# A change to a kernel

A Trainium2 kernel in Tile. Each change is traced through the code before it is run; then its result is given, and at the end why.

## The inputs

From the reference program:

~~~python
D_MODEL = 1024
BATCH = 1
SEQ = 256
DEPTH = 2
PLE_DIM = 256
N_HEADS = 16
HEAD_DIM = 64
ATT_DIM = N_HEADS * HEAD_DIM
NSA_KV_HEADS = 4
NSA_KV_DIM = NSA_KV_HEADS * HEAD_DIM
CMP_BLOCK = 32
CMP_STRIDE = 16
CMP_HIDDEN = 256
SEL_BLOCK = 64
SEL_TOPN = 16
WINDOW = 512
NSA_Q_BLOCK = 64
NSA_PROJ = ATT_DIM + 6 * NSA_KV_DIM + 3 * N_HEADS
MOBA_KV_HEADS = 4
MOBA_KV_DIM = MOBA_KV_HEADS * HEAD_DIM
MOBA_BLOCK = 256
MOBA_TOPK = 3
MOBA_Q_BLOCK = 16
N_GROUPS = 4
EXPERTS_PER_GROUP = 8
N_EXPERTS = N_GROUPS * EXPERTS_PER_GROUP
TOPK_IN_GROUP = 2
D_EXPERT = 128
NORM_EPS = 1e-6
FORCED_SCORE = 1e9
DEPTH_2 = 4
N_MIXERS = 3
N_SUB = 3
D_FF = 2816
MACARON_W = 0.5
N_A = (DEPTH_2 + 2) // 3
N_B = (DEPTH_2 + 1) // 3
N_C = DEPTH_2 // 3
N_A_VRES = max(N_A - 1, 0)
RW_HEAD = 64
RW_HEADS = D_MODEL // RW_HEAD
RW_DECAY_LORA = max(32, int(round(1.8 * D_MODEL ** 0.5 / 32)) * 32)
RW_AAA_LORA = max(32, int(round(1.8 * D_MODEL ** 0.5 / 32)) * 32)
RW_GN_EPS = 64e-5
MB_GROUPS = 8
def setup_inputs(seed=0):
    out = dict(first_inputs(seed))
    for name, value in second_inputs(seed + 1).items():
        if name != "x":
            out[name + "_2"] = value
    return out
def setup_inputs(seed=0):
    import zlib
    import numpy as np
    out = dict(_drawn_inputs(seed))
    spreads = {}
    factors = {'a_ck_pos': 3.877,
     'k_norm_shared': 2.956,
     'b_q_norm': 2.739,
     'moe_b_expert': 2.916,
     'rw_w1_2': 8.0,
     'rw_w2_2': 8.0,
     'rw_a0_2': 8.0,
     'rw_k_k_2': 4.356,
     'rw_k_a_2': 4.149,
     'rw_ln_w_2': 7.653,
     'rw_ln_b_2': 8.0,
     'rw_v0_2': 8.0,
     'rw_v1_2': 3.424,
     'rw_v2_2': 3.397,
     'mb_conv_b_2': 8.0,
     'mb_D_2': 5.038,
     'mb_norm_g_2': 5.744,
     'sw_q_norm_2': 8.0,
     'sw_k_norm_2': 8.0,
     'sw_sinks_2': 200.0}
    for name, (base, spread) in spreads.items():
        noise = np.random.default_rng([zlib.crc32(name.encode()), seed]).standard_normal(out[name].shape)
        drawn = base * np.exp(spread * noise) if base else spread * noise
        out[name] = jnp.asarray(drawn.astype(out[name].dtype))
    for name, factor in factors.items():
        out[name] = (out[name] * factor).astype(out[name].dtype)
    return out
~~~

## The kernel

This version passes the check below. Parts that the changes do not touch are left out, as marked.

~~~python
import numpy as np
from contextlib import ExitStack
import concourse.bass as bass
import concourse.bacc as bacc
import concourse.tile as tile
from concourse import mybir
from concourse.bass_utils import run_bass_kernel_spmd
FT = mybir.dt.float32
I32 = mybir.dt.int32
FR = mybir.dt.float32r
AF = mybir.ActivationFunctionType
OP = mybir.AluOpType
AX = mybir.AxisListType
PSUM = bass.MemoryType.PSUM
DRAM = bass.MemoryType.DRAM
D, S, FF = 1024, 256, 2816
# ... lines 17 to 63 left out
VC, NV = vec_layout()
# ... lines 65 to 69 left out
    two = lambda v: np.concatenate([v, v]).reshape(128, 1)
# ... lines 71 to 105 left out
def _consts():
# ... lines 107 to 112 left out
    hs = np.zeros((128, 30), np.float32)
# ... lines 114 to 129 left out
CC, NCST = {}, 0
# ... lines 131 to 133 left out
def _alibi():
# ... lines 135 to 142 left out
    cb = np.full((2, 128, 16, 32), -1e30, np.float32)
# ... lines 144 to 149 left out
def prepare(x):
    x = {k: np.asarray(v) for k, v in x.items()}
    A = {}
# ... lines 153 to 164 left out
    for c in ("k", "v"):
        A[f"c{c}1"] = np.ascontiguousarray(x[f"a_c{c}_w1"][0].reshape(2, 8, 128, 256).transpose(0, 2, 1, 3)).reshape(2, 128, 2048)
        w2 = x[f"a_c{c}_w2"][0]
        if c == "k":
            w2 = np.concatenate([w2, w2], 1)
# ... lines 170 to 181 left out
    A["adaw"] = np.ascontiguousarray(x["ada_w_2"].reshape(4, D, 36, 2, 128).transpose(0, 2, 4, 3, 1)).reshape(4, 36, 128, 2048)
# ... lines 183 to 188 left out
    for j in range(2):
        A[f"l1a{j}"] = _tiles(l1[j][:, :128], 128)[0]
        A[f"l1b{j}"] = _tiles(l1[j][:, 128:], l1[j].shape[1] - 128)[0]
        w2 = [_pad_rows(x["rw_w2_2"][j], 0, 128), _pad_rows(x["rw_a2_2"][j], 64, 128),
              x["rw_g2_2"][j, :128], _pad_rows(x["rw_g2_2"][j, 128:], 0, 128)]
        if j:
            w2.append(_pad_rows(x["rw_v2_2"][0], 32, 128))
        A[f"l2{j}"] = np.ascontiguousarray(np.stack(w2))
# ... lines 197 to 210 left out
class Kern:
    def __init__(self, tc, A, out, ctx, nd=44, ns=10):
        self.tc, self.nc, self.A, self.out = tc, tc.nc, A, out
# ... lines 214 to 222 left out
        self.pt = ep(name="pt", bufs=2, space=PSUM)
# ... lines 224 to 237 left out
        cc = lambda n: self.cst[:, CC[n][0]:CC[n][0] + CC[n][1]]
        self.cc = cc
        self.ident, self.ones = cc("ident"), cc("ones")
# ... lines 241 to 244 left out
        self.gap, self.nready = 0, 2
# ... lines 246 to 251 left out
        self.eps, self.junk = (self.cp.tile([128, 1], FT, name=n) for n in ("eps", "junk"))
        nc.vector.memset(self.eps, EPS)
# ... lines 254 to 257 left out
        self.bg, self.ready, self.rate, self.arate, self.acc, self.since, self.ahead, self.spare = [], [], 0.0, 0.0, 0.0, 0, False, True
        self.mod, self.after, self.nx = {}, [], []
        self.nst, self.begin = 8, False
    def v(self, name, k=0, n=1):
        return self.vec[:, VC[name] + k:VC[name] + k + n]
    def hsel(self, t):
        return self.cc("hsel")[:, 14 - 2 * t:30 - 2 * t]
    def d(self, name, dt=FT):
        return self.dp.tile([128, 516], dt, name=name, tag="d")[:, :512]
    def t2(self, name, dt=FT):
        return self.tp.tile([128, 512], dt, name=name, tag="t2")
# ... lines 269 to 272 left out
    def ps(self, name="ps"):
        return self.pp.tile([128, 512], FT, name=name, tag="ps")
    def ptile(self, name="pt"):
        return self.pt.tile([128, 512], FT, name=name, tag="pt")
    def otile(self, name="po"):
        return self.po.tile([128, 512], FT, name=name, tag="po")
    def mm(self, out, lhsT, rhs, start=True, stop=True):
        self.nc.tensor.matmul(out, lhsT, rhs, start=start, stop=stop)
    def raw(self, ap, n):
        r = self.buffer()
        self.nc.sync.dma_start(r[:, :n], ap)
        return r
    def buffer(self, first=False):
        if first:
            return self.rawp.tile([128, 2048], FT, name="raw", tag="raw")
        self.turn += 1
        if self.ahead and self.turn % 2:
            return self.big("raw")
        return self.rawp.tile([128, 2048], FT, name="raw", tag="raw")
    def wtile(self, ap, n, k):
        r = self.raw(ap, n) if ap is not None else self.first
        H = self.hp.tile([128, 2048], FR, name="wH", tag="wH")
        L = self.hp.tile([128, 2048], FR, name="wL", tag="wL")
        cuts = lambda c: [(a, min(n, a + c)) for a in range(0, n, c)]
        parts = lambda c: cuts((k + c - 1) // c * (n // k))
# ... lines 298 to 304 stand in the diff
        if self.skip:
            self.skip -= 1
            return
        self.acc += self.rate if rate is None else rate
        while self.acc >= 1:
# ... lines 310 to 316 stand in the diff
        while self.ready:
            self.ada_run()
    def mm3(self, out, W, c0, c1, X, start=True, stop=True):
        H, L = W
        K = H.shape[1]
        for k in range(K):
            XH, XL = X[k]
            self.mm(out, H[:, k, c0:c1], XH, start and k == 0, False)
            self.mm(out, H[:, k, c0:c1], XL, False, False)
        for k in range(K):
            self.mm(out, L[:, k, c0:c1], X[k][0], False, stop and k == K - 1)
    def mm3s(self, outs, W, X):
        H, L = W
        K = H.shape[1]
        for out, c0, c1 in outs:
            for k in range(K):
                self.mm(out, H[:, k, c0:c1], X[k][0], k == 0, False)
                self.mm(out, H[:, k, c0:c1], X[k][1], False, False)
        for out, c0, c1 in outs:
            for k in range(K):
                self.mm(out, L[:, k, c0:c1], X[k][0], False, k == K - 1)
    def mm3w(self, out, W, c0, c1, X, start=True, stop=True):
        H, L = W
        K = H.shape[1]
        for k in range(K):
            self.mm(out, H[:, k, c0:c1], X[k], start and k == 0, False)
        for k in range(K):
            self.mm(out[:, :256], L[:, k, c0:c1], X[k][:, :256], False, stop and k == K - 1)
    def mm3t(self, out, W, c0, c1, X, qt):
        H, L = W
        K = H.shape[1]
        q = slice(qt * 128, qt * 128 + 128)
        for k in range(K):
            XH, XL = X[k]
            self.mm(out, XH[:, q], H[:, k, c0:c1], k == 0, False)
            self.mm(out, XL[:, q], H[:, k, c0:c1], False, False)
        for k in range(K):
            self.mm(out, X[k][0][:, q], L[:, k, c0:c1], False, k == K - 1)
    def fr_list(self, name, n):
        out = []
        for a in range(0, n, 2):
            h, l = self.d(name + "H", FR), self.d(name + "L", FR)
            for b in range(min(2, n - a)):
                out.append((h[:, b * 256:b * 256 + 256], l[:, b * 256:b * 256 + 256]))
        return out
    def split(self, dst, src):
        self.nc.scalar.activation(dst[0], src, AF.Copy)
        self.nc.vector.tensor_tensor(dst[1], src, dst[0], OP.subtract)
    def stat(self, k):
# ... lines 366 to 370 left out
        if self.nst == 1:
            nc.scalar.activation(self.ssum, self.X[:, k], AF.Square)
            self.tail = [self.ssum]
        else:
            sq = self.t2("sq")[:, :256]
            nc.scalar.activation(sq, self.X[:, k], AF.Square)
            if self.nst <= self.npool:
                nc.gpsimd.tensor_tensor(self.ssum, self.ssum, sq, OP.add)
            else:
                self.tail.append(sq)
        if self.nst == self.npre_sqrt:
            nc.scalar.activation(self.junk, self.ssum[:, 0:1], AF.Sqrt)
        if self.nst == 8:
            st = self.st = self.pss.tile([128, 512], FT, name="st", tag="st")
            self.mm(st[:, 0:2], self.zero[:, 0:1].to_broadcast([128, 128]), self.zero[:, 0:2], True, False)
            for n, t in enumerate(self.tail):
                for q in range(2):
                    self.mm(st[:, q:q + 1], t[:, q * 128:q * 128 + 128], self.ones[:, 0:1], False, n == len(self.tail) - 1 and q == 1)
    def rstd(self):
        r = self.s("r", 2)
        self.nc.scalar.activation(r, self.st[:, 0:2], AF.Sqrt, bias=self.eps, scale=1.0 / D)
        self.nc.vector.reciprocal(r, r)
        return r
    def rstd_b(self, both=False):
        r = self.rstd()
        p = self.ps("rb")
        for q in range(2):
            self.mm(p[:, q * 128:q * 128 + 128], r[:, q:q + 1].to_broadcast([128, 128]), self.ident)
# ... lines 399 to 401 left out
    def setup(self):
        self.nx = self.after.pop(0)() if self.after else []
        self.XN = [[] for _ in self.nx]
        self.xt = [None for _ in self.nx]
    def scaled(self, k):
        nc = self.nc
        for n, (g, b) in enumerate(self.nx):
# ... lines 409 to 411 left out
            if k % 2 == 0:
                self.xt[n] = [self.dp.tile([128, 516], FR, name=m, tag="d") for m in ("xnH", "xnL")]
                if b is not None:
                    h, l = (t.rearrange("p (c x) -> p c x", c=2)[:, :, 256:] for t in self.xt[n])
                    sh = b(k, 2).unsqueeze(2).to_broadcast([128, 2, 2])
                    nc.gpsimd.tensor_copy(h, sh)
                    nc.gpsimd.tensor_tensor(l, sh, h, OP.subtract)
# ... lines 419 to 422 left out
            else:
                nc.scalar.activation(h[:, :256], self.X[:, k], AF.Copy, scale=g(k))
            nc.vector.scalar_tensor_tensor(l[:, :256], self.X[:, k], g(k), h[:, :256], op0=OP.mult, op1=OP.subtract)
            self.XN[n].append((h, l))
    def routed(self, k, g):
        nc = self.nc
        if k == 0:
            self.wr = self.d("wr")
            nc.scalar.dma_start(self.wr[:, :288], self.A["rout"][self.imoe])
            self.rt, self.XT, self.U = self.ptile("rt"), [], []
        if k % 2 == 0:
            self.U.append(self.d("u"))
# ... lines 435 to 474 left out
    def resid(self, k, src, gate=None):
# ... lines 476 to 483 left out
    def q_proj(self, ap, X, rb=None, half=None):
# ... lines 485 to 504 left out
        W = self.wtile(ap[0], 2048, 8)
        for w in range(4):
# ... lines 507 to 511 left out
            if w < 3:
                W = self.wtile(ap[w + 1], 2048, 8)
            if w == 2:
                apply(0, r)
            sq = self.t2("qsq")
# ... lines 517 to 526 left out
    def load_sel(self, n):
        out = []
        for i in range(n):
            a = self.d("sel")
            self.nc.scalar.dma_start(a[:32], self.A["sel"][i])
            out.append(a)
        return lambda t: out[t // 4][:32, (t % 4) * 128:(t % 4) * 128 + 128]
    def gain(self, kname, qname):
        g = self.s("gn", 1)
        self.nc.vector.scalar_tensor_tensor(g, self.v(kname), 0.125, self.v(qname), op0=OP.mult, op1=OP.mult)
        return g
    def k_proj(self, ap, X, g, rs=None):
        nc = self.nc
        W = self.wtile(ap, 2048, 8)
# ... lines 541 to 543 left out
        sq = self.t2("ksq")
        if rs is None:
            nc.scalar.activation(sq, p, AF.Square)
        else:
            for q in range(2):
                nc.scalar.activation(sq[:, q * 256:q * 256 + 256], p[:, q * 256:q * 256 + 256], AF.Square, scale=rs[:, q:q + 1])
        r = self.s("kr", 8)
        nc.vector.tensor_reduce(r, sq.rearrange("p (a b) -> p a b", b=64), AX.X, OP.add)
        nc.scalar.activation(r, r, AF.Sqrt, bias=self.eps, scale=1.0 / 64)
        nc.vector.reciprocal(r, r)
        if rs is not None:
            nc.vector.tensor_tensor(r.rearrange("p (q h) -> p q h", q=2), r.rearrange("p (q h) -> p q h", q=2),
                                    rs.unsqueeze(2).to_broadcast([128, 2, 4]), OP.mult)
        k = self.t2("k")
        nc.vector.tensor_tensor(k.rearrange("p (a b) -> p a b", b=64), p.rearrange("p (a b) -> p a b", b=64),
                                r.unsqueeze(2).to_broadcast([128, 8, 64]), OP.mult)
        def finish():
            pt = self.ptile()
            for pr in range(2):
                for q in range(2):
                    nc.tensor.transpose(pt[:, pr * 256 + q * 128:pr * 256 + q * 128 + 128],
                                        k[:, q * 256 + pr * 128:q * 256 + pr * 128 + 128], self.ident)
            out = []
            for pr in range(2):
                kp = self.d("KP")
                nc.gpsimd.memset(kp, 0.0)
                for h in range(2):
                    rows = slice(h * 64, h * 64 + 64)
                    nc.vector.tensor_scalar(kp[rows, h * 256:h * 256 + 256], pt[rows, pr * 256:pr * 256 + 256],
                                            g[rows], None, op0=OP.mult)
                out.append(kp.rearrange("p (h k) -> p h k", h=2))
            return out
        return finish
    def v_proj(self, ap, X, rs=None):
        W = self.wtile(ap, 2048, 8)
# ... lines 579 to 582 left out
        for q in range(2):
            self.nc.scalar.activation(v[:, q * 256:q * 256 + 256], p[:, q * 256:q * 256 + 256], AF.Copy, scale=1.0 if rs is None else rs[:, q:q + 1])
        return v.rearrange("p (q c) -> p q c", q=2)
    def pipe(self, units):
        live = []
        for u in units:
            live.append(u)
            live = [g for g in live if next(g, self) is not self]
            self.tick(self.arate)
        while live:
            live = [g for g in live if next(g, self) is not self]
    def attend(self, Q, branches, bias, sink=False, first=None):
# ... lines 595 to 597 left out
        def unit(t, q, bi):
            K, V, gate = branches[bi]
            pr = t // 4
            nk = 128 * (q + 1)
            p = self.ps("s").rearrange("p (h k) -> p h k", h=2)
            self.mm(p[:, :, :nk], Q[t][:, q * 128:q * 128 + 128], K[pr][:, :, :nk])
            yield
            sb = self.d("sb").rearrange("p (h k) -> p h k", h=2)
            m = self.s("m", 8)
            for h in range(2):
                b = bias(t, h)[:, 256 - nk:256]
# ... lines 609 to 613 left out
            if sink:
                nc.vector.tensor_tensor(m[:, 6:8], sk, m[:, 0:2], OP.subtract)
            yield
            for h in range(2):
                nc.scalar.activation(sb[:, h, :nk], sb[:, h, :nk], AF.Exp, bias=m[:, 2 + h:3 + h], accum_out=m[:, 4 + h:5 + h])
            if sink:
                nc.scalar.activation(m[:, 6:8], m[:, 6:8], AF.Exp)
            yield
# ... lines 622 to 625 left out
            nc.vector.reciprocal(m[:, 4:6], m[:, 4:6])
# ... lines 627 to 630 left out
            pt = self.ptile()
            for h in range(2):
                for kt in range(q + 1):
                    nc.tensor.transpose(pt[:, (h * (q + 1) + kt) * 128:(h * (q + 1) + kt) * 128 + 128],
                                        sb[:, h, kt * 128:kt * 128 + 128], self.ident)
            yield
            P = self.d("PT")
            n = 2 * (q + 1) * 128
            nc.scalar.activation(P[:, :n], pt[:, :n], AF.Copy)
            if bi == 0:
                acc[t, q] = self.otile()[:, :128]
                if first is not None:
                    first(acc[t, q], t, q)
            po = acc[t, q]
            for h in range(2):
                g = 2 * pr + h
                for kt in range(q + 1):
                    self.mm(po[h * 64:h * 64 + 64], V[:, kt, g * 64:g * 64 + 64],
                            P[:, (h * (q + 1) + kt) * 128:(h * (q + 1) + kt) * 128 + 128],
                            first is None and bi == 0 and kt == 0, bi == len(branches) - 1 and kt == q)
# ... lines 651 to 656 stand in the diff
        out = []
        for i in range(8):
            a = self.d("al")
            self.nc.sync.dma_start(a, self.A["alibi"][i])
            out.append(a)
        return lambda t, h: out[t][:, h * 256:h * 256 + 256]
    def narrow(self, ap, n, X):
        W = self.wtile(ap, 8 * n, 8)
# ... lines 665 to 744 stand in the diff
        src = []
        for w in range(2):
            W = self.wtile(A["nsa_kv"][w] if w else None, 2048, 8)
            p = self.ps()
            for m in range(2):
                self.mm3(p[:, m * 256:m * 256 + 256], W, m * 128, m * 128 + 128, X)
            if w == 0:
                self.first_stat()
                rs, rb = self.rstd_b(True)
                nc.vector.tensor_copy(self.identR, self.ident)
                nc.vector.tensor_copy(self.sumR, self.cc("sum4"))
            b = self.d("cT")
# ... lines 757 to 775 stand in the diff
        pt = self.ptile()
        for q in range(2):
            nc.tensor.transpose(pt[:, q * 64:q * 64 + 48], sg[:48, q * 128:q * 128 + 128], self.ident[:48, :48])
# ... lines 779 to 785 stand in the diff
            b = self.d("cb")
            nc.scalar.dma_start(b, A["cmpb"][q])
            cb.append(b)
        PC = {}
        def compressed(h):
            for q in range(2):
                p = self.ps("sc")[:, :256]
                for t in range(4):
                    self.mm(p[:, t * 64:t * 64 + 64], Q[4 * h + t][:, q * 128:q * 128 + 128], KC[:, h * 64:h * 64 + 64])
                sc = self.t2("sc")[:, :256]
                v3 = sc.rearrange("p (s n) -> p s n", s=8)
                nc.vector.tensor_tensor(sc, p, cb[q][:, h * 256:h * 256 + 256], OP.add)
                m = self.s("cm", 16)
                nc.vector.tensor_reduce(m[:, :8], v3, AX.X, OP.max)
                nc.vector.tensor_scalar(m[:, :8], m[:, :8], -1e20, None, op0=OP.max)
                nc.vector.tensor_tensor(v3, v3, m[:, :8].unsqueeze(2).to_broadcast([128, 8, 32]), OP.subtract)
# ... lines 802 to 804 left out
                nc.vector.reciprocal(m[:, 8:16], m[:, 8:16])
                nc.vector.tensor_tensor(m[:, 8:16], m[:, 8:16], G[q][:, 8 * h:8 * h + 8], OP.mult)
                nc.vector.tensor_tensor(v3, v3, m[:, 8:16].unsqueeze(2).to_broadcast([128, 8, 32]), OP.mult)
                pt = self.ptile()
                for b in range(2):
                    nc.tensor.transpose(pt[:, b * 128:b * 128 + 128], sc[:, b * 128:b * 128 + 128], self.ident)
                pc = self.d("PC")[:, :256]
                nc.scalar.activation(pc, pt[:, :256], AF.Copy)
                PC[h, q] = pc
        Kw = self.k_proj(A["nsa_kv"][4], X, self.gain("ak2", "aq"), rs)
# ... lines 815 to 817 left out
        bias = self.load_alibi()
        Kw = Kw()
        compressed(1)
        def first(po, t, q):
            o = (t // 4) * 256 + (t % 2) * 128
            self.mm(po, VCS[:, o:o + 128], PC[t // 4, q][:, (t // 2 % 2) * 128:(t // 2 % 2) * 128 + 128], True, False)
# ... lines 824 to 827 left out
        O = self.attend(Q, [(Ks, Vs, gate(1)), (Kw, Vw, gate(2))], bias, first=first)
        self.moe_pre(0)
        self.out_proj("nsa_o", A["nsa_o"], O, spare=2)
    def moba(self):
        A = self.A
# ... lines 833 to 835 left out
        K = self.k_proj(A["mo_kv"][0], Xk, self.gain("ks", "bq"), rs)
        rest()
        V = self.v_proj(A["mo_kv"][1], Xk, rs)
        bias = self.load_alibi()
        K = K()
        O = self.attend(Q, [(K, V, None)], bias)
        self.moe_pre(1)
        self.out_proj("mo_o", A["mo_o"], O, spare=2)
    def swa(self, i):
        A = self.A
        X = self.adaln(i, 1)
        Q, rest = self.q_proj(A["swq"], X)
        K = self.k_proj(A["swkv"][0], X, self.gain("sk", "sq"))
# ... lines 849 to 855 left out
    def mraw(self, n, ap):
        kinds = ("raw", "wH", "wL", "raw", "wH", "wL", "raw", "big", "big", "big", "d", "d", "d")
        k = kinds[n] if n < 13 else kinds[(n - 14) % 13]
        if k == "d":
            t = [self.d("mp") for _ in range(4)]
# ... lines 861 to 863 left out
        pool = {"raw": self.rawp, "wH": self.hp, "wL": self.hp, "big": self.bp}[k]
# ... lines 865 to 868 left out
        A = self.A
        return [A["mgu"][i, 4 * Q + e] if e < 4 else A["mdn"][i, 4 * Q + 2 * e - 8:4 * Q + 2 * e - 6].rearrange("e p c -> p e c")
                for Q in range(8) for e in range(6)]
    def moe_pre(self, i):
        self.pre = [None] * 10
        for ap in self.moe_loads(i)[10:14]:
            t = [self.d("mp") for _ in range(4)]
            for c in range(4):
                self.nc.sync.dma_start(t[c], ap[:, c * 512:c * 512 + 512] if len(ap.shape) == 2 else ap[:, c // 2, c % 2 * 512:c % 2 * 512 + 512])
            self.pre.append(t)
    def moe(self, i):
        nc, A = self.nc, self.A
        self.ahead = self.spare = False
# ... lines 882 to 890 left out
        pt = self.ptile()
        for q in range(2):
            nc.tensor.transpose(pt[:, q * 64:q * 64 + 36], lg[:36, q * 128:q * 128 + 128], self.ident[:36, :36])
# ... lines 894 to 896 left out
        at = lambda o, n: z[:, o:o + 2 * n].rearrange("p (q n) -> p q n", q=2)
        bc = lambda t, n: t.to_broadcast([128, 2, n])
        l3, e4, pen = at(0, 36), at(72, 4), at(80, 4)
        gm, gs, t0, m1, m2, w1, w2 = (at(88 + 2 * c, 1) for c in range(7))
        el, o1, o2, tmp, cw, rs = (at(112 + 64 * c, 32) for c in range(6))
        tt, red = nc.vector.tensor_tensor, nc.vector.tensor_reduce
        c2 = lambda n, k: self.cc(n)[:, :k].unsqueeze(1).to_broadcast([128, 2, k])
        for q in range(2):
            nc.vector.scalar_tensor_tensor(l3[:, q], pt[:, q * 64:q * 64 + 36], r[:, q:q + 1], self.v(f"rb{i}", 0, 36), op0=OP.mult, op1=OP.add)
# ... lines 906 to 931 left out
        pr = self.ptile("rank")
        on = self.ones[:, 0:1].to_broadcast([128, 128])
        self.mm(pr[:, 0:64], self.cc("ls"), tmp.rearrange("p q n -> p (q n)"), True, False)
        self.mm(pr[:, 32:64], on, asg[:, 0], False, True)
        nc.vector.scalar_tensor_tensor(w1, w2, 1.0, gs, op0=OP.add, op1=OP.mult)
# ... lines 937 to 943 left out
        G = [None] * 4
# ... lines 945 to 960 left out
        def gather(b):
# ... lines 962 to 982 left out
            for e in range(4):
                rows = slice(32 * e, 32 * e + 32)
                tt(c[rows, :, 1], pc[rows, :, 2 + 2 * e], pc[rows, :, 3 + 2 * e], OP.add)
            SC[b] = c
        def experts(Q):
# ... lines 988 to 998 left out
            pt = self.ptile("hT")
# ... lines 1000 to 1012 left out
        def scatter(Q):
            pt = self.ptile("gt")
# ... lines 1015 to 1038 left out
        def plan():
            y, z = self.s("more", 64), self.s("more", 64)
            cnt, xb, cum, idx, off = y[:, 0:32], y[:, 32:64], z[:, 0:32], z[:, 32:48], z[:, 48:64]
            T = self.t2("T").rearrange("p (b e) -> p b e", b=16)
# ... lines 1043 to 1078 left out
        for Q in range(8):
# ... lines 1080 to 1094 left out
            for n in range(len(WT), min(48, 6 * Q + 6 + 14)):
                WT.append(self.mraw(n, loads[n]))
# ... lines 1097 to 1100 left out
    def moe_block(self, block, off, rs, cw, Xt, rt):
# ... lines 1102 to 1104 left out
        for q in range(2):
            nc.vector.tensor_tensor(s[:, q:q + 1], rs[:, q, bass.ds(e, 1)], off, OP.subtract)
# ... lines 1107 to 1109 left out
        for q in range(2):
            for g in (gf, gr):
                nc.vector.tensor_scalar(g[:, q * 32:q * 32 + 32], self.cc("i32"), s[:, q:q + 1], None, op0=OP.is_equal)
# ... lines 1113 to 1119 left out
        pg = self.ptile("lg")
        for q in range(2):
            nc.tensor.transpose(pg[:32, q * 128:q * 128 + 128], gf[:, q * 32:q * 32 + 32], self.ident)
# ... lines 1123 to 1132 left out
        self.mm(pe[:32, :256], self.cc("sum4"), x4[:, :256])
        pc = self.ptile("lc")
# ... lines 1135 to 1138 left out
        nc.scalar.activation(t[:32, :128], pe[:32, :128], AF.Silu, scale=s[:32, 7:8])
        nc.vector.scalar_tensor_tensor(t[:32, :128], pe[:32, 128:256], s[:32, 6:7], t[:32, :128], op0=OP.mult, op1=OP.mult)
        ph = self.ptile("lh")
        nc.tensor.transpose(ph[:, :32], t[:32, :128], self.ident[:32, :32])
        nc.vector.tensor_copy(t[:, 128:160], ph[:, :32])
        ys = []
        for h in range(2):
# ... lines 1146 to 1149 left out
            ys.append(yy)
        for w in range(4):
            po = self.otile("lsc")
# ... lines 1153 to 1157 left out
    def ple(self, i):
        nc, A = self.nc, self.A
# ... lines 1160 to 1163 left out
        for w in range(4):
            W = self.wtile(A["pg"][i, w], 2048, 8)
            pg, pj = self.ps("pg"), self.otile("pj")
# ... lines 1167 to 1171 left out
            nc.vector.tensor_tensor(sg.rearrange("p (m c) -> p m c", m=2), pg.rearrange("p (m c) -> p m c", m=2),
                                    rb.unsqueeze(1).to_broadcast([128, 2, 256]), OP.mult)
# ... lines 1174 to 1177 left out
    def ada_start(self):
        nc, A = self.nc, self.A
# ... lines 1180 to 1182 left out
        self.cb = self.cp.tile([128, D], FT, name="cb")
        for h in range(2):
            p = self.otile("cb")
            for k in range(4):
                self.mm(p[:, k * 128:k * 128 + 128], c[:, 4 * h + k:4 * h + k + 1].to_broadcast([128, 128]), self.ident)
            nc.vector.tensor_copy(self.cb[:, h * 512:h * 512 + 512], p)
        self.raws = {}
    def ada_queue(self, i):
        self.raws[i] = self.cp.tile([128, 2, 72], FT, name=f"modr{i}", tag="modr", bufs=2)
        self.mod[i] = self.cp.tile([128, 72], FT, name=f"mod{i}")
        self.nc.sync.dma_start(self.mod[i], self.A["adab"][i])
        self.bg += [(i, b) for b in range(36)]
    def ada_load(self):
        if self.bg:
            i, b = self.bg.pop(0)
            w = self.buffer() if self.rate else self.big("raw")
            self.nc.sync.dma_start(w, self.A["adaw"][i, b])
            self.ready.append((i, b, w))
    def ada_run(self):
        if not self.ready and self.spare:
            self.ada_load()
# ... lines 1204 to 1214 stand in the diff
            self.ada_run()
        m = self.mod[i][:, s * 24:s * 24 + 24]
        for h in range(2):
            nc.vector.tensor_tensor(m, m, self.raws[i][:, h, s * 24:s * 24 + 24], OP.add)
        nc.vector.scalar_tensor_tensor(m[:, 8:16], m[:, 8:16], 1.0, self.v(f"ng{i}{s}", 0, 8), op0=OP.add, op1=OP.mult)
        if s != 1:
            nc.vector.tensor_scalar(m[:, 16:24], m[:, 16:24], 0.5, None, op0=OP.mult)
    def shift(self, i, s):
        return lambda k: self.mod[i][:, s * 24 + k:s * 24 + k + 1]
    def scale(self, i, s):
        return lambda k: self.mod[i][:, s * 24 + 8 + k:s * 24 + 9 + k]
    def gate(self, i, s):
        return lambda k: self.mod[i][:, s * 24 + 16 + k:s * 24 + 17 + k]
    def adaln(self, i, s):
        return self.norm_split(self.rstd_b(), self.scale(i, s), self.shift(i, s))
    def lora_rows(self, p, W, c0, c1, row, xs, k):
        self.mm(p[row:row + c1 - c0], W[:, k, c0:c1], xs, k == 0, k == 7)
    def rwkv(self, i, j):
        nc, A = self.nc, self.A
# ... lines 1234 to 1243 left out
        LC = self.big("lc")
        nc.gpsimd.memset(LC[:, 0:1], 0.0)
        h, dx = [], []
        for w in range(4):
            a, b = self.d("h"), self.d("dx")
            for m in range(2):
                k = 2 * w + m
                u = self.t2("u")[:, :256]
                nc.vector.scalar_tensor_tensor(u, self.X[:, k], self.scale(i, 1)(k), rb, op0=OP.mult, op1=OP.mult)
                nc.scalar.activation(a[:, m * 256:m * 256 + 256], u, AF.Identity, bias=self.shift(i, 1)(k))
            a3, b3 = (t.rearrange("p (m t) -> p m t", m=2) for t in (a, b))
            nc.vector.tensor_tensor(b3[:, :, 1:], a3[:, :, :255], a3[:, :, 1:], OP.subtract)
            nc.vector.tensor_scalar(b3[:, :, 0:1], a3[:, :, 0:1], -1.0, None, op0=OP.mult)
            h.append(a)
            dx.append(b)
        def mixes(c):
            t = [self.d("mx") for _ in range(4)]
# ... lines 1261 to 1270 left out
        def proj(widx, X, name, out):
            for w in range(4):
                W = self.wtile(A["rkv"][j, widx, w], 2048, 8)
# ... lines 1274 to 1277 left out
                out.append(o)
                if name == "v" and vres:
                    f = self.t2("vf")
                    nc.scalar.dma_start(f, self.vfd[w])
                    nc.vector.tensor_tensor(f, f, p, OP.subtract)
# ... lines 1283 to 1286 left out
                yield
        def lora2(W, X, base, name, dst=None):
            out = []
            for w in range(4):
                p = self.ps()
                o = self.d(name) if dst is None else dst[:, w * 512:w * 512 + 512]
                for m in range(2):
                    k = 2 * w + m
                    for n, (ww, x) in enumerate(zip(W, X)):
                        self.mm(p[:, m * 256:m * 256 + 256], ww[:, k * 128:k * 128 + 128], x, n == 0, n == len(W) - 1)
                    if base is not None:
                        nc.scalar.activation(o[:, m * 256:m * 256 + 256], p[:, m * 256:m * 256 + 256], AF.Sigmoid, bias=base(k))
                if base is None:
                    nc.scalar.activation(o, p, AF.Copy)
                out.append(o)
            return out
        n2 = 192 if vres else 160
        l2 = lambda c: self.raw(A[f"l2{j}"][c], 1024)
        kt, r, v, sv = [], [], [], None
        kproj = proj(1, mixed(2, "kx"), "k", kt)
        next(kproj)
        l1a = self.raw(A[f"l1a{j}"], 1024)[:, :1024].rearrange("p (k c) -> p k c", k=8)
        xw, xa = mixes(1), mixes(4)
        next(kproj)
        p1 = self.otile("l1")
# ... lines 1312 to 1318 left out
        next(kproj)
        a = lora2([l2(1)], [tw], lambda k: vj("a0", k), "a")
        rproj = proj(0, mixed(0, "rx"), "r", r)
        next(kproj)
# ... lines 1323 to 1326 left out
        st = self.otile("kst")
        for w in range(4):
            sq = self.t2("sq")
            for m in range(2):
                k = 2 * w + m
                sl = slice(m * 256, m * 256 + 256)
                nc.scalar.activation(sq[:, sl], kt[w][:, sl], AF.Square, scale=vj("k_k", k))
# ... lines 1334 to 1345 left out
        def prep(w):
# ... lines 1347 to 1363 left out
            for m in range(2):
# ... lines 1365 to 1369 left out
                for hh in range(2):
                    rows = slice(hh * 64, hh * 64 + 64)
# ... lines 1372 to 1377 left out
        def inter(w):
            for k in (2 * w, 2 * w + 1):
# ... lines 1380 to 1389 left out
                for hh in range(2):
                    rows = slice(hh * 64, hh * 64 + 64)
                    nc.scalar.activation(x4(am)[rows, :, 0:64], x4(pe_)[rows, :, hh * 64:hh * 64 + 64], AF.Copy)
                AM.append(am)
        def reads(w):
            for m in range(2):
                k, sl = 2 * w + m, slice(m * 256, m * 256 + 256)
                pt = self.ptile()
# ... lines 1398 to 1405 left out
            for m in range(2):
                for c in range(4):
                    for hh in range(2):
                        rows = slice(hh * 64, hh * 64 + 64)
# ... lines 1410 to 1469 left out
        for rows, c0 in ((slice(0, 128), 0), (slice(32, 64), 32), (slice(96, 128), 32)):
# ... lines 1471 to 1484 left out
        for _ in lt:
            pass
        bd = [self.big("bd")]
        nc.gpsimd.memset(bd[0], 0.0)
        two = (nc.vector.tensor_copy, lambda o, i: nc.scalar.activation(o, i, AF.Copy))
# ... lines 1490 to 1501 left out
        bd = [t.rearrange("p (m x) -> p m x", m=16) for t in bd]
        for half in range(2):
            h16 = slice(16 * half, 16 * half + 16)
            for q in range(4):
                rows = slice(32 * q, 32 * q + 32)
# ... lines 1507 to 1528 left out
        def values(c):
            SV = SU[c] = self.big("sv")[:, :1024]
            for hf in range(2):
                pt = self.ptile("pv")
# ... lines 1533 to 1536 left out
        def solve(c):
# ... lines 1538 to 1541 left out
            else:
                S = self.d("SP")
# ... lines 1544 to 1547 left out
                for hf in range(2):
                    z4 = Z[c % 2][hf].rearrange("p (k h v) -> p k h v", k=4, h=2)
                    for hh in range(2):
                        rows = slice(hh * 64, hh * 64 + 64)
# ... lines 1552 to 1569 left out
        def read(c):
            SV = SU[c]
            py = self.otile("py")
            for k in range(8):
                rows, w, m = slice(k % 2 * 64, k % 2 * 64 + 64), k // 2, k % 2
# ... lines 1575 to 1580 left out
            yc, sq = self.t2("yc"), self.t2("ysq")
# ... lines 1582 to 1587 left out
        def back(c, yc):
            pt = self.ptile("pyt")
# ... lines 1590 to 1623 left out
    def mamba(self, i):
        nc, A = self.nc, self.A
# ... lines 1626 to 1629 left out
        de, one = mt[1][:32, 256:], mt[1][:32, :256]
# ... lines 1631 to 1648 left out
        pt = self.ptile()
        for n, src in enumerate((ac[:, :128], ac[:, 128:], dt[:, :128], dt[:, 128:], de[:, :128])):
# ... lines 1651 to 1657 left out
        W = load()
        def renew():
            nonlocal W
            W = load()
# ... lines 1662 to 1680 left out
        pr = lambda T, g: T[g // 2][:, (g % 2) * 256:(g % 2) * 256 + 256]
# ... lines 1682 to 1684 left out
        def inside(g, xs):
            B, C = pr(Bs, g), pr(Cs, g)
            out = []
            for c in range(2):
                q = slice(c * 128, c * 128 + 128)
                pc = self.ps("cb")
# ... lines 1691 to 1699 left out
                cb, xd = self.t2("cbm"), self.t2("xd")
# ... lines 1701 to 1705 left out
                G = self.d("G")
# ... lines 1707 to 1719 left out
        def group(g, xs, z):
# ... lines 1721 to 1723 left out
            for c in range(2):
                q = slice(c * 128, c * 128 + 128)
                cb, xd, G = out[c]
# ... lines 1727 to 1731 left out
                py = self.otile("py")
# ... lines 1733 to 1745 left out
            sq = self.t2("ysq")
# ... lines 1747 to 1772 left out
        ps = {}
# ... lines 1774 to 1805 left out
        for _ in normed(1, chain(1)):
# ... lines 1807 to 1809 left out
    def ffn(self, i, s):
        nc, A = self.nc, self.A
# ... lines 1812 to 1815 left out
        G = [self.d("g", FR) for _ in range(NF)]
# ... lines 1817 to 1823 left out
        for j in range(NF):
            W = self.wtile(A["fin"][n, j], 2048, 8)
# ... lines 1826 to 1836 left out
            else:
                H, L = W
# ... lines 1839 to 1854 left out
        for dd in range(8):
            p = self.ps()
            for h in range(2):
                W = self.wtile(A["fout"][n, dd, h], 11 * 128, 11)
# ... lines 1859 to 1868 left out
    def first_stat(self):
# ... lines 1870 to 1872 left out
        for k in range(8):
            sq = self.t2("sq")[:, :256]
# ... lines 1875 to 1893 left out
    K.after = [lambda: by("ln_mix0"), moe(0), lambda: by("ln_ple0"), lambda: by("kv_norm", "ln_mix1"), moe(1), lambda: by("ln_ple1"), ada(0, 0)]
# ... lines 1895 to 1898 left out
        K.ahead = True
        K.rate, K.arate = K.rates[i]
        K.nsa() if i == 0 else K.moba()
        K.moe(i)
        K.ahead = True
        K.ple(i)
    for i in range(4):
        K.rate, K.arate = K.rates[2 + 3 * i]
        K.ffn(i, 0)
        K.rate, K.arate = K.rates[3 + 3 * i]
# ... lines 1909 to 1914 left out
        K.ahead = True
        K.rate, K.arate = K.rates[4 + 3 * i]
        K.ffn(i, 2)
def kernel(**inputs):
    A = prepare(inputs)
# ... lines 1920 to 1927 left out
def emit(tc, A, out, stages=None, nd=44, hook=None):
# ... lines 1929 to 1935 left out
~~~

## The check

Each version is built for the chip and then run in the instruction-level simulator with its race detector on. The run must end, and the outputs must be finite and agree with the reference within bounds. A version can fail by a data race, a semaphore race, a deadlock, NaN or inf, wrong values, a read of memory that it has not written, or a refusal by the build. The simulator fills memory that was never written with NaN and refuses most reads of bytes that still belong to an earlier tile. Tile gives a tile its slot at its first write; tiles of one tag take their slots in the order in which the code first writes them, while other ready work may be reordered; a deadlock over slots is found when the kernel is built. The race detector takes semaphore waits and drains, with what follows from them, as order. Queue order serves between TensorE's matmuls and transposes, except in the row-tile case below; on another engine it does not order a compute instruction's write after an earlier compute instruction's read, whatever the distance. It also counts as data races, when nothing orders them, two engines on one PSUM bank and 32-partition quadrant, reads included; two matmuls from different row tiles of one tiling mode into one bank and quadrant; and two Pool instructions in which different Q7 cores both read or both write the same 16 partitions, the cores being counted from each operand's start partition. A wait on an engine's compute instruction covers its earlier compute instructions. Most reads of SBUF or PSUM bytes last written under another tensor's name are refused, padding included.

## Change 1, to the kernel above

~~~diff
--- before.py
+++ after.py
@@ -298,7 +298,7 @@
         for a, b in parts(self.cut):
             self.nc.scalar.activation(H[:, a:b], r[:, a:b], AF.Copy)
         for a, b in parts(self.cutl):
-            self.nc.vector.tensor_tensor(L[:, a:b], r[:, a:b], H[:, a:b], OP.subtract)
+            self.low_ins = self.nc.vector.tensor_tensor(L[:, a:b], r[:, a:b], H[:, a:b], OP.subtract).ins
         self.tick()
         return (H[:, :n].rearrange("p (k c) -> p k c", k=k), L[:, :n].rearrange("p (k c) -> p k c", k=k))
     def tick(self, rate=None):
@@ -310,7 +310,7 @@
             self.acc -= 1
             self.ada_run()
         self.since += 1
-        if self.ahead and self.since > self.gap and len(self.ready) < self.nready:
+        if self.rate and self.ahead and self.since > self.gap and len(self.ready) < self.nready:
             self.ada_load()
     def hold(self):
         self.ahead = False
@@ -651,6 +651,9 @@
             if bi == len(branches) - 1:
                 yield
                 self.split((OUT[t][0][:, q * 128:q * 128 + 128], OUT[t][1][:, q * 128:q * 128 + 128]), po)
+        if not self.rate:
+            for _ in range(2):
+                self.ada_load()
         self.pipe(unit(t, q, bi) for t in range(8) for q in range(2) for bi in range(len(branches)))
         return OUT
     def load_alibi(self):
@@ -665,80 +668,82 @@
         p = self.ps()
         self.mm3(p[:n, :256], W, 0, n, X)
         return p
-    def compress(self, c, src, norm_g):
-        nc = self.nc
-        pos = self.v("pos" + c, 0, 32)
-        blk = [self.d("blk") for _ in range(2)]
-        for hi in range(2):
-            for g in range(4):
-                rows = slice((g % 2) * 64, (g % 2) * 64 + 64)
-                tok = src[rows, (g // 2) * 256:(g // 2) * 256 + 256].rearrange("p (n r) -> p r n", r=16)
-                for par in range(2):
-                    o = blk[hi][par * 64:par * 64 + 64, :480].rearrange("p (l m) -> p l m", l=8)
-                    nc.vector.tensor_tensor(o[:, :, g * 15:g * 15 + 15], tok[:, par::2, hi:hi + 15],
-                                            pos[rows, 16 * hi + par:16 * hi + 16:2].unsqueeze(2).to_broadcast([64, 8, 15]), OP.add)
-        yield
+    def compress(self, srcs, norm_g):
+        nc, blks = self.nc, []
+        for c, src in zip("kv", srcs):
+            pos = self.v("pos" + c, 0, 32)
+            blk = [self.d("blk") for _ in range(2)]
+            for hi in range(2):
+                for g in range(4):
+                    rows = slice((g % 2) * 64, (g % 2) * 64 + 64)
+                    tok = src[rows, (g // 2) * 256:(g // 2) * 256 + 256].rearrange("p (n r) -> p r n", r=16)
+                    for par in range(2):
+                        o = blk[hi][par * 64:par * 64 + 64, :480].rearrange("p (l m) -> p l m", l=8)
+                        nc.vector.tensor_tensor(o[:, :, g * 15:g * 15 + 15], tok[:, par::2, hi:hi + 15],
+                                                pos[rows, 16 * hi + par:16 * hi + 16:2].unsqueeze(2).to_broadcast([64, 8, 15]), OP.add)
+            blks.append(blk)
+            yield
         p = self.ps()
         for hi in range(2):
-            w1 = self.raw(self.A[f"c{c}1"][hi], 2048)
+            w1 = [self.raw(self.A[f"c{c}1"][hi], 2048) for c in "kv"]
             for lc in range(8):
-                self.mm(p[:60, :256], blk[hi][:, lc * 60:lc * 60 + 60], w1[:, lc * 256:lc * 256 + 256], hi + lc == 0, hi == 1 and lc == 7)
+                for n in range(2):
+                    self.mm(p[n * 64:n * 64 + 60, :256], blks[n][hi][:, lc * 60:lc * 60 + 60], w1[n][:, lc * 256:lc * 256 + 256], hi + lc == 0, hi == 1 and lc == 7)
         hid = self.t2("hid")
-        nc.scalar.activation(hid[:60, :256], p[:60, :256], AF.Gelu_apprx_tanh)
-        yield
-        pt = self.ptile()
-        for b in range(2):
-            nc.tensor.transpose(pt[:, b * 64:b * 64 + 60], hid[:60, b * 128:b * 128 + 128], self.ident[:60, :60])
-        hT = pt[:, :128].rearrange("p (c m) -> p c m", c=2)[:, :, :60]
-        if c == "k":
-            w2 = self.raw(self.A["ck2"], 256)
-            h = self.t2("hT")[:, :128].rearrange("p (c m) -> p c m", c=2)
-            nc.vector.tensor_copy(h[:, :, :60], hT)
-            yield
-            q = self.ps()
-            for b in range(2):
-                self.mm(q[:, :60], w2[:, b * 128:b * 128 + 128], h[:, b, :60], b == 0, b == 1)
-            sq = self.t2("csq")
-            nc.scalar.activation(sq[:, :60], q[:, :60], AF.Square)
-            kc = self.t2("kc")
-            nc.vector.tensor_scalar(kc[:, :60], q[:, :60], norm_g, None, op0=OP.mult)
-            yield
-            q2 = self.ps()
-            self.mm(q2[:, :60], self.cc("bd"), sq[:, :60])
-            r = self.t2("cr")
-            nc.scalar.activation(r[:, :60], q2[:, :60], AF.Sqrt, bias=self.eps, scale=1.0 / 64)
-            nc.vector.reciprocal(r[:, :60], r[:, :60])
-            out = self.d("KC")
-            nc.gpsimd.memset(out[:, :128], 0.0)
-            o = out[:, :128].rearrange("p (a h n) -> p a h n", a=2, h=2)
-            for h in range(2):
-                rows = slice(h * 64, h * 64 + 64)
-                a = kc[rows, :60].rearrange("p (a h n) -> p a h n", a=2, h=2)[:, :, h]
-                b = r[rows, :60].rearrange("p (a h n) -> p a h n", a=2, h=2)[:, :, h]
-                nc.vector.tensor_tensor(o[rows, :, h, :15], a, b, OP.mult)
-            yield out
-            return
-        w2 = self.raw(self.A["cv2"], 128)
+        for n in range(2):
+            nc.scalar.activation(hid[n * 64:n * 64 + 60, :256], p[n * 64:n * 64 + 60, :256], AF.Gelu_apprx_tanh)
+        w2 = self.raw(self.A["ck2"], 256)
+        w2v = self.raw(self.A["cv2"], 128)
         hpad = self.d("hpad")
         nc.gpsimd.memset(hpad, 0.0)
+        yield
+        pts = self.ptile(), self.otile()
+        for n, pt in enumerate(pts):
+            r = slice(n * 64, n * 64 + 60)
+            for b in range(2):
+                nc.tensor.transpose(pt[:, b * 64:b * 64 + 60], hid[r, b * 128:b * 128 + 128], self.ident[r, r])
+        hT = [pt[:, :128].rearrange("p (c m) -> p c m", c=2)[:, :, :60] for pt in pts]
+        h = self.t2("hT")[:, :128].rearrange("p (c m) -> p c m", c=2)
+        nc.vector.tensor_copy(h[:, :, :60], hT[0])
         hv = hpad.rearrange("p (c a t h n) -> p c a t h n", c=2, a=2, t=2, h=2)
-        hs = hT.rearrange("p c (a h n) -> p c a h n", a=2, h=2)
+        hs = hT[1].rearrange("p c (a h n) -> p c a h n", a=2, h=2)
         for t2 in range(2):
-            for h in range(2):
+            for hh in range(2):
                 for b in range(2):
-                    nc.vector.tensor_copy(hv[:, b, :, t2, h, :15], hs[:, b, :, h])
+                    nc.vector.tensor_copy(hv[:, b, :, t2, hh, :15], hs[:, b, :, hh])
         yield
-        out = self.d("VC")
-        nc.gpsimd.memset(out, 0.0)
+        q = self.ps()
+        for b in range(2):
+            self.mm(q[:, :60], w2[:, b * 128:b * 128 + 128], h[:, b, :60], b == 0, b == 1)
+        sq = self.t2("csq")
+        nc.scalar.activation(sq[:, :60], q[:, :60], AF.Square)
+        kc = self.t2("kc")
+        nc.vector.tensor_scalar(kc[:, :60], q[:, :60], norm_g, None, op0=OP.mult)
+        VC_ = self.d("VC")
+        nc.gpsimd.memset(VC_, 0.0)
         for pr in range(2):
             q = self.ps()
             for b in range(2):
-                self.mm(q[:, :64], hpad[:, b * 256 + pr * 128:b * 256 + pr * 128 + 128], w2[:, b * 64:b * 64 + 64], b == 0, b == 1)
+                self.mm(q[:, :64], hpad[:, b * 256 + pr * 128:b * 256 + pr * 128 + 128], w2v[:, b * 64:b * 64 + 64], b == 0, b == 1)
             for t2 in range(2):
-                for h in range(2):
-                    rows = slice(t2 * 64 + h * 32, t2 * 64 + h * 32 + 32)
-                    nc.vector.tensor_copy(out[rows, pr * 256 + t2 * 128 + h * 64:pr * 256 + t2 * 128 + h * 64 + 64], q[rows, :64])
-        yield out
+                for hh in range(2):
+                    rows = slice(t2 * 64 + hh * 32, t2 * 64 + hh * 32 + 32)
+                    nc.vector.tensor_copy(VC_[rows, pr * 256 + t2 * 128 + hh * 64:pr * 256 + t2 * 128 + hh * 64 + 64], q[rows, :64])
+        yield
+        q2 = self.ps()
+        self.mm(q2[:, :60], self.cc("bd"), sq[:, :60])
+        r = self.t2("cr")
+        nc.scalar.activation(r[:, :60], q2[:, :60], AF.Sqrt, bias=self.eps, scale=1.0 / 64)
+        nc.vector.reciprocal(r[:, :60], r[:, :60])
+        out = self.d("KC")
+        nc.gpsimd.memset(out[:, :128], 0.0)
+        o = out[:, :128].rearrange("p (a h n) -> p a h n", a=2, h=2)
+        for hh in range(2):
+            rows = slice(hh * 64, hh * 64 + 64)
+            a = kc[rows, :60].rearrange("p (a h n) -> p a h n", a=2, h=2)[:, :, hh]
+            b = r[rows, :60].rearrange("p (a h n) -> p a h n", a=2, h=2)[:, :, hh]
+            nc.vector.tensor_tensor(o[rows, :, hh, :15], a, b, OP.mult)
+        yield out, VC_
     def nsa(self):
         nc, A = self.nc, self.A
         X = self.XN[0]
@@ -757,19 +762,16 @@
             nc.vector.tensor_tensor(b.rearrange("p (m c) -> p m c", m=2), p.rearrange("p (m c) -> p m c", m=2),
                                     rb.unsqueeze(1).to_broadcast([128, 2, 256]), OP.mult)
             src.append(b)
-        ck = self.compress("k", src[0], self.gain("ak0", "aq"))
-        cv = self.compress("v", src[1], None)
-        next(ck)
+        comp = self.compress(src, self.gain("ak0", "aq"))
+        next(comp)
         Ks = self.k_proj(A["nsa_kv"][2], X, self.gain("ak1", "aq"), rs)
-        next(cv)
-        next(ck)
+        next(comp)
         Vs = self.v_proj(A["nsa_kv"][3], X, rs)
-        next(cv)
-        next(ck)
+        next(comp)
         Ks = Ks()
-        next(ck)
-        next(cv)
+        next(comp)
         p = self.narrow(A["nsa_g"], 48, X)
+        next(comp)
         sg = self.t2("sg")
         nc.vector.tensor_tensor(sg[:48, :256], p[:48, :256], rb[:48], OP.mult)
         nc.scalar.activation(sg[:48, :256], sg[:48, :256], AF.Sigmoid)
@@ -779,7 +781,7 @@
         G = self.s("G0", 48), self.s("G1", 48)
         for q in range(2):
             nc.vector.tensor_copy(G[q], pt[:, q * 64:q * 64 + 48])
-        KC, VCS = next(ck), next(cv)
+        KC, VCS = next(comp)
         Q, rest = self.q_proj(A["nsa_q"], X, rb)
         cb = []
         for q in range(2):
@@ -1204,11 +1206,12 @@
         if self.ready:
             i, b, w = self.ready.pop(0)
             self.since = 0
-            for h in range(2):
-                for m in range(2):
-                    wm = w[:, m * D + h * 512:m * D + h * 512 + 512]
-                    self.nc.vector.tensor_tensor_reduce(wm, wm, self.cb[:, h * 512:h * 512 + 512], 1.0, 0.0, OP.mult, OP.add,
-                                                        self.raws[i][:, h, 2 * b + m:2 * b + m + 1])
+            with self.tc.issue_after(self.low_ins):
+                for h in range(2):
+                    for m in range(2):
+                        wm = w[:, m * D + h * 512:m * D + h * 512 + 512]
+                        self.nc.vector.tensor_tensor_reduce(wm, wm, self.cb[:, h * 512:h * 512 + 512], 1.0, 0.0, OP.mult, OP.add,
+                                                            self.raws[i][:, h, 2 * b + m:2 * b + m + 1])
     def ada_done(self, i, s):
         nc = self.nc
         while any(u[0] == i and u[1] < 12 * s + 12 for u in self.ready + self.bg):
~~~

### Trace

1. The hunks, in order.
- `wtile`: keeps the last `L` subtract as `self.low_ins`.
- `tick`: the look-ahead `ada_load` also needs `self.rate`.
- `attend`: two `ada_load()` calls when `rate` is 0; tag of `self.big`.
- `compress`: k and v merged; one `ps` tile `p` with k at partitions 0-59 and v at 64-123; two `w1` raw tiles per `hi`; `w2`, `w2v`, `hpad` allocated earlier; transposes go to a `pt` tile and a `po` tile; `VC_` built before `KC`.
- `nsa`: six `next(comp)` calls replace five of `ck` and four of `cv`.
- `ada_run`: four VectorE reduces placed under `issue_after(self.low_ins)`.

2. Generator count. Yields: two in the `zip("kv", srcs)` loop, one after the gelu, one after the `hv` copies, one after `VC_`, and the final `yield out, VC_`: six. Calls in `nsa`: before `k_proj`, before `v_proj`, before `Ks()`, before `narrow`, after `narrow`, and `KC, VCS = next(comp)`: six. The sixth returns the pair.

3. Do two accumulation groups in one bank clash? The line is `self.mm(p[n * 64:n * 64 + 60, :256], ..., hi + lc == 0, hi == 1 and lc == 7)`. At hi=0, lc=0: n=0 starts on partitions 0-59, n=1 starts on 64-123. The Trainium skill, PSUM — Partial Sum Buffer, states that a starting matmul clears the bits only over the quadrants it writes, and that groups in different quadrants of a bank are independent. n=0 covers quadrants 0-1, n=1 quadrants 2-3. At hi=0, lc=4 and at hi=1, lc=7 both add where their own bits are set. Both use inputs on partitions 0-127, the same row tile, and different column tiles at 0 and 64. The sums survive.

4. Gelu and transposes. The gelu writes `hid[0:60, :256]` and `hid[64:124, :256]`; the transposes read exactly `hid[r, b*128:b*128+128]` with `r` = 0:60 and 64:124. For n=1, `self.ident[r, r]` is the diagonal block, an identity of size 60 starting at partition 64, the same start as `hid[r]`. These are two row tiles, 0 and 64. Do they share a bank? n=0 writes `self.ptile()`, n=1 writes `self.otile()`: two live tiles of different pools, so different banks. `hT` reads columns 0-59 and 64-123 of each, which b=0 and b=1 wrote. No unwritten byte is read here.

5. Slots of tag `raw` during the first matmul. `buffer()` increments `turn` and returns `big("raw")` on odd turns when `ahead` is set; `K.ahead = True` precedes `K.nsa()`. So each pair `w1` is one `big` and one `rawp` tile. At hi=0 both are live together, released after lc=7; at hi=1 the next pair follows. The `bufs` of `rawp` and `bp` are left out; `mraw` lists three `raw` and three `big` kinds, which fits pools of several slots. No `tick` lies inside this loop, so no new `ready` tile is taken there.

6. Lifetimes of `w2` and `w2v`. They are loaded in segment 3, before `Ks()`, and read in segment 5, after `narrow`. One is `big`, one is `rawp`. Between them `narrow` calls `wtile`, taking one more buffer, and `tick` may load an ada block. Question: can a later load wait on a slot whose release needs that load? With a nonzero `rate`, `len(self.ready) < self.nready` caps the held ada tiles at 2, alternating pools by `turn`. Worst case in one pool: one ada tile or two, one `w2`, one `narrow` weight. The `narrow` weight's raw tile is released after its `H`/`L` split, which depends on neither `w2` nor `w2v`. An ada tile is released by `ada_run`, traced later under `issue_after` of an earlier `L` subtract, possibly that of `narrow`. A cycle needs the `narrow` load to find its pool full of `w2` and ada tiles. With `rate` 0 the changed `tick` loads nothing before `attend`. The rates and pool sizes are left out, so the printed lines show no cycle.

7. Slots of tag `ps` around `narrow`. `p = self.narrow(...)` holds one `ps` tile; segment 5 then takes three `q` tiles, and only afterwards `tensor_tensor(sg[:48, :256], p[:48, :256], rb[:48])` reads `p`. Each `q` is released by its own readers: `sq` and `kc` for the first, four `VC_` copies for the others. None of these depends on `sg`, so with one slot beside `p` the three rotate. That reader of `p` depends only on `p`, `rb` and a `t2` slot for `sg`. The `ps` count is left out; `attend` keeps `p` across a yield in a pipeline, so the tag is already shared by overlapping units.

8. Tags `t2` and `pt`. `k` from the first `k_proj` lives until `Ks()`; `hid` is written in segment 3 and read in segment 4, overlapping `k` alone. `h` is read in segment 5; `sq` and `kc` live to segment 6 beside `sg`, then `r`. Peak: `sq`, `kc`, with `sg` or `r`, four if `sg` is unreleased, and `sg` is released by its transposes independently. The earlier code held `sq`, `kc`, `sg`, `r` across the same span. For `pt` with `bufs=2`: `Ks()` takes one, segment 4 one; each is released by VectorE copies that need nothing later. The `po` tile is released by the eight `hv` copies. No slot demand grows beyond one tile.

9. Two engines on one bank. `q[:, :60]` is read by ScalarE (`sq`) and VectorE (`kc`) within one tile, which Tile serializes per bank; these lines are carried over unchanged in order. Both gelus are ScalarE. `pts` readers are VectorE only. The Pool memsets of `hpad`, `VC_` and `out[:, :128]` each cover partitions 0-127 of separate tiles, core k on its own 16 partitions. Nothing collides.

10. Values and names. `w2` is `ck2` with 256 columns, read at `b*128`; `w2v` is `cv2` with 128 columns, read at `b*64`. `hT[0]` (k) feeds `h`, `hT[1]` (v) feeds `hv`. The loop variable became `hh`, so `h` stays the tile. For pr=1, t2=1, hh=1: rows 96-127, columns 448-511 of `VC_`, within 512. `VC_` does not shadow `VC`. The arithmetic is unchanged.

11. `self.low_ins`. `wtile` sets it before its `self.tick()`, and `nsa` begins with `wtile`, so it exists at every printed path into `ada_run`. The edge points from a later traced VectorE instruction to an earlier one, adding order in trace direction only. The `L` subtract reads `r` and `H`, not `raws` or `cb`. The slot consequence is the one of step 6.

12. `ada_load` in `attend`. With `rate` 0, two `big("raw")` tiles join `ready`. `hold` drains `while self.ready`, and `ada_done` runs until its blocks are gone from `ready + bg`. An empty `bg` makes the call do nothing. The earlier `tick` also held up to `nready` = 2 such `big` tiles. Every block is still loaded once and reduced once.

13. Weighing. No fault follows from the printed lines. The possible ones are a slot cycle from the longer lives of `w2` and `w2v` with the new order edge, resting on pool sizes left out, and the two groups in one bank. The riskiest new access is the v matmul into `p[64:124, :256]`, closed by the offset `n * 64`, which keeps its start flag off quadrants 0-1; the row-tile transposes are closed by `pts = self.ptile(), self.otile()`. The forecast is a pass.

Verdict before the run: it passes the check (chance of passing: 77 in 100).

### Result

The version passed the check.

## Why change 1 passed

A near version failed with a data race:

~~~text
PsumBankConflict: PSUM bank conflict (core 0): PE WRITE(pt_539) and the earlier PE WRITE(pt_539) both use PSUM bank 4, partitions 0-31, and nothing orders them: the earlier instruction is PE instruction #262 and engine PE is only synchronized with PE instructions through #244. PSUM collision: two Tensor Engine matmuls from different row tiles (stationary operands at SBUF partitions 0 and 64, tiling mode 64x128) write the same PSUM bank quadrant (partitions 0-127 and 0-127) without ordering. The PE array runs different row tiles of one tiling mode concurrently; on trn2 this is NRT error 1004 (PSUM_COLLISION) at 4 or more fp32 columns per matmul and silently wrong sums at 1-2 columns.
[cut]
~~~

From that version to this one:

~~~diff
--- before.py
+++ after.py
@@ -698,10 +698,10 @@
         nc.gpsimd.memset(hpad, 0.0)
         yield
-        pt = self.ptile()
-        for n in range(2):
+        pts = self.ptile(), self.otile()
+        for n, pt in enumerate(pts):
             r = slice(n * 64, n * 64 + 60)
             for b in range(2):
-                nc.tensor.transpose(pt[:, n * 128 + b * 64:n * 128 + b * 64 + 60], hid[r, b * 128:b * 128 + 128], self.ident[r, r])
-        hT = [pt[:, n * 128:n * 128 + 128].rearrange("p (c m) -> p c m", c=2)[:, :, :60] for n in range(2)]
+                nc.tensor.transpose(pt[:, b * 64:b * 64 + 60], hid[r, b * 128:b * 128 + 128], self.ident[r, r])
+        hT = [pt[:, :128].rearrange("p (c m) -> p c m", c=2)[:, :, :60] for pt in pts]
         h = self.t2("hT")[:, :128].rearrange("p (c m) -> p c m", c=2)
         nc.vector.tensor_copy(h[:, :, :60], hT[0])
~~~

The weakest place is the merged transpose loop in `compress`. For n=0 the operands are `hid[r, ...]` and `self.ident[r, r]` from partition 0; for n=1 they start at partition 64. These are two row tiles, and both write all 128 output partitions. The deciding rule is in the Trainium skill, PSUM — Partial Sum Buffer: TensorE writes from different row tiles of one tiling mode into one bank and quadrant collide unless software orders them. The message states the same.

The near version had `pt = self.ptile()` and wrote `pt[:, n * 128 + b * 64:n * 128 + b * 64 + 60]`: columns 0-59 and 64-123 for k, 128-187 and 192-251 for v, disjoint but inside one 512-column bank. The message names `pt_539` for both writes, stationary operands at partitions 0 and 64, and bank 4; the pair is likely an n=1 transpose against an n=0 one. At 60 columns this is the error 1004 case on the chip (not run).

`pts = self.ptile(), self.otile()` gives each row tile its own live tile, hence its own bank. Before the change, each call transposed only `hid[:60, ...]`, one row tile, so queue order served. The shared `p` holds because `n * 64` separates the quadrants within one row tile.

The trace in hindsight. Step 4 decided it: it found row tiles 0 and 64 and closed them with two tiles of different pools. Step 3 closed the shared accumulation bank correctly.

Step 8's "No slot demand grows beyond one tile" holds only if it is counted tag by tag: `src[1]` and two pairs of `blk` are live together in tag `d` both before and after the change, but `w2` and `w2v` are now held with the `narrow` weight, three raw buffers where the earlier code held two, and the `po` tile is a second addition.

Steps 5, 6, 7 and 12 rested on left-out pool sizes and rates. The pass settles those doubts for this build: no slot cycle arises from `w2`, `w2v` or `issue_after`.

To carry over. When a change stacks two streams at partitions 0 and 64 and feeds both to TensorE, check the start partition of each matmul's or transpose's inputs and the bank and quadrants of its output. Different row tiles of one tiling mode writing the same partitions need separate banks (here separate PSUM tiles) unless software orders them; disjoint columns of one bank are not enough.
